# A change to a kernel

A Trainium2 kernel in Tile. Each change is traced through the code before it is run; then its result is given, and at the end why.

## The inputs

From the reference program:

~~~python
D_MODEL = 1024
BATCH = 1
SEQ = 1024
DEPTH = 1
GRID_W = 64
CTX_LEN = 256
N_MIXERS = 3
N_MOD = 6
NORM_EPS = 1e-6
FFN_HIDDEN = ((8 * D_MODEL + 3 * 256 - 1) // (3 * 256)) * 256
S5_GROUP_CH = 16
S5_GROUPS = D_MODEL // S5_GROUP_CH
S5_STATE = 64
SSD_D_INNER = 2 * D_MODEL
SSD_HEADDIM = 64
SSD_HEADS = SSD_D_INNER // SSD_HEADDIM
SSD_GROUPS = 8
SSD_HPG = SSD_HEADS // SSD_GROUPS
SSD_STATE = 128
SSD_CONV = 5
SSD_CHUNK = 128
SSD_BC_DIM = 2 * 2 * SSD_GROUPS * SSD_STATE
SSD_CONV_DIM = SSD_D_INNER + SSD_BC_DIM
SSD_IN_DIM = SSD_D_INNER + SSD_CONV_DIM + 2 * SSD_HEADS
NA_HEADS = 16
NA_HEAD_DIM = D_MODEL // NA_HEADS
NA_ROWS = 8
NA_COLS = 16
N_S5 = (DEPTH + N_MIXERS - 1) // N_MIXERS
N_SSD = (DEPTH + N_MIXERS - 2) // N_MIXERS
N_NA = (DEPTH + N_MIXERS - 3) // N_MIXERS
kernel_name = "hybrid_s5_ssd_natten_prefix_dit"
F32 = jnp.float32
~~~

## The kernel

This version passes the check below. Parts that the changes do not touch are left out, as marked.

~~~python
import math
from contextlib import ExitStack
from itertools import chain
import numpy as np
import concourse.bass as bass
import concourse.tile as tile
from concourse import mybir
F32 = mybir.dt.float32
R32 = mybir.dt.float32r
I32 = mybir.dt.int32
AF = mybir.ActivationFunctionType
OP = mybir.AluOpType
AX = mybir.AxisListType
P = 128
D = 1024
SEQ = 1024
CTX = 256
FH = 2816
NFT = FH // P
T = 8
G = 64
HC = 16
NS = 64
EPS = 1e-6
# ... lines 25 to 33 stand in the diff
TWO_PI_1 = 6.28125
TWO_PI_2 = float(np.float32(2 * math.pi - 6.28125))
TWO_PI_3 = 2 * math.pi - 6.28125 - TWO_PI_2
def s5_ffn_kernel(tc, a, out):
    nc = tc.nc
    V, S, E, PE, SY = nc.vector, nc.scalar, nc.gpsimd, nc.tensor, nc.sync
    ctx = ExitStack()
    with ctx:
        ctx.enter_context(tc.manual_schedule())
        sb = ctx.enter_context(tc.tile_pool(name="sb", bufs=1))
        def region(tag, kb, dt=F32):
            return sb.tile([P, int(kb * 256)], dt, tag=tag, name=tag)
        def view(reg, kb, shape, parts=P):
            off = int(round(kb * 256))
            n = int(np.prod(shape))
            v = reg[:parts, off:off + n]
            if len(shape) > 1:
                names = "abcdef"[:len(shape)]
                v = v.rearrange(f"p ({' '.join(names)}) -> p {' '.join(names)}",
                                **{k: d for k, d in zip(names, shape)})
            return v
        ENG = {"S": S, "V": V, "E": E}
        R0 = region("r0", 7)
        RA = region("ra", 80.5)
        RU = region("ru", 40)
        RC = [region(f"c{i}", 16) for i in range(4)]
        RXa, RXc = region("rxa", 8), region("rxc", 8)
        RW = region("rw", 6)
        def bc(ap, axis, n):
            sh = list(ap.shape)
            sh.insert(axis, n)
            return ap.unsqueeze(axis).to_broadcast(sh)
        def tt(o, x, y, op, eng=V):
            eng.tensor_tensor(out=o, in0=x, in1=y, op=op)
        def stt(o, x, s, y, op0, op1, eng=V):
            eng.scalar_tensor_tensor(out=o, in0=x, scalar=s, in1=y, op0=op0, op1=op1)
        def ts(o, x, s1, op0, s2=None, op1=None, eng=V):
            if op1 is None:
                eng.tensor_scalar(out=o, in0=x, scalar1=s1, scalar2=None, op0=op0)
            else:
                eng.tensor_scalar(out=o, in0=x, scalar1=s1, scalar2=s2, op0=op0, op1=op1)
        MUL, ADD, SUB = OP.mult, OP.add, OP.subtract
        pos = [0.0]
        def small(shape, parts=P):
            v = view(R0, pos[0], shape, parts)
            pos[0] += int(np.prod(shape)) / 256
            assert pos[0] <= 7, pos[0]
            return v
        cpk = small([HC + 3 * P + HC + 4 + T + 16 + 8])
        ident, blk, sel = (cpk[:, HC + i * P:HC + (i + 1) * P] for i in range(3))
        o_ = HC + 3 * P
# ... lines 85 to 91 stand in the diff
        LS = small([2, 3, G])
        KD = small([2, 4, 2, HC])[:, 0]
        scs, sc3 = small([8, 2]), small([8, 3])
        rsb, mod2, epsc = small([P + 32]), small([2, T]), small([2])
        mcol = small([4, T])
        ssq, ss2, rt, rtt = small([T, 4]), small([T]), small([T]), small([T])
        frs = small([T])
        STB = 20.125
        STQ = [view(RA, STB * q + 0.125, [160, 2, 16]) for q in range(4)]
        STE = view(RA, 0, [4, 161, 2, 16]).rearrange("p q c r e -> p c q r e")[:, 1:]
        U = view(RU, 0, [G, 160])
        Y = view(RU, 0, [8, T, P])
        CL = [view(r, 0, [2, 2, 8, T, HC]) for r in RC]
        dr = ctx.enter_context(tc.tile_pool(name="dram", bufs=1, space=bass.MemoryType.DRAM))
        psA = tc.tile_pool(name="psA", bufs=1, space=bass.MemoryType.PSUM, reuse_waits="tile")
        pA = psA.__enter__()
        def pool(name):
            p_ = tc.tile_pool(name=name, bufs=1, space=bass.MemoryType.PSUM, reuse_waits="tile")
            return p_, p_.__enter__()
# ... lines 111 to 115 left out
        psW, pW = pool("psW")
        NW = [4]
        def pw(shape=(4, P)):
            return pW.tile([P] + list(shape), F32, tag="w", name="pw", bufs=NW[0])
        def pv2():
            return pW.tile([P, 2, 512], F32, tag="v", name="pv", bufs=2)
# ... lines 122 to 128 stand in the diff
        SY.dma_start(ctxT, a["ctxT"])
        S.dma_start(cpk, a["cpk"])
        S.dma_start(modb, a["modb"])
        S.dma_start(nrm, a["nrm"])
        BXY = view(RC[0], 0, [2, 2, 2, 16, HC])
        SY.dma_start(BXY[:, 0], a["bxy"][:, 0])
        stage = [[view(r, kb, [2, 512]) for r, kb in ((RC[3], 0), (RC[3], 4), (RC[2], 0), (RC[2], 4), (RC[0], 8), (RC[0], 12),
                                                      (RA, 34), (RA, 38))],
                 [view(RA, 42 + 4 * i, [2, 512]) for i in range(8)]]
        adaw = a["ada_w"]
        def ada1_load(h):
            for k in range(8):
                SY.dma_start(stage[h][k], adaw[k * P:(k + 1) * P, 0:2048].rearrange("p (b n) -> p b n", b=2)[:, :, 512 * h:512 * h + 512])
# ... lines 142 to 144 left out
        def ps_(i):
# ... lines 146 to 160 left out
        for i in range(10):
            src = X[:, 8 * i:8 * i + 8] if i < 8 else ctxT[:, 32 * i - 256:32 * i - 224]
# ... lines 163 to 172 left out
        k2, k1, p1, dt, k4, kp, pp, sp, cs, pr, lrep, limp, r2p, snp, ta_, tb_ = [ps_(i) for i in range(16)]
        k3, r1, pw2, be, al, rp, r2, u2, pw3, sn, q1, q2, tc_, td_ = [t_(i) for i in range(14)]
# ... lines 175 to 253 left out
        def dup(pt, src):
            for d in range(2):
                sl = slice(64 * d, 64 * d + 64)
# ... lines 257 to 270 left out
        S.activation(rsb, rsb, AF.Sqrt, bias=epsc[:, 0:1], scale=1.0 / D)
        LB = view(RC[2], 8, [2, T, P])
# ... lines 273 to 292 left out
        def power8():
            pt = pv2()[:, 0, 0:128].rearrange("p (r q d e) -> p r q d e", r=2, q=8, d=2)
            for gp in range(2):
                for d in range(2):
                    sl = slice(64 * d, 64 * d + 64)
# ... lines 298 to 303 left out
        def powers(*ps_):
            t2 = view(RXc, 3, [G])
            t3 = lbt[:, 448:512]
# ... lines 307 to 332 left out
        def bl_make(hb, o2=None):
# ... lines 334 to 337 left out
            for i in range(2):
                l_ = bc((LBP[hb][:, i] if hb in LBP else LB[:, i, :, es]).rearrange("p s g -> p g s"), 3, HC)
                tt(o2 if i and o2 is not None else bls(hb)[i], bc(BXY[:, b // 2 % 2, i, d, 8 * (b % 2):8 * (b % 2) + 8], 2, T), l_, MUL, E if hb in PMUL else V)
        LBP = {}
        def lb_psum(hb, eng=V):
# ... lines 343 to 347 left out
            src = LB[:, :, :, 64 * d + 8 * b:64 * d + 8 * b + 8]
# ... lines 349 to 357 left out
        def bl_tr(hb, copy=True):
# ... lines 359 to 388 left out
        def mix_cols(h, eng=V):
# ... lines 390 to 405 left out
        def u_lat(b, n0=0):
# ... lines 407 to 418 left out
        def ada_load(m):
            while ada_at[0] < min(64, m):
                i = ada_at[0]
                h, k, b = i // 32, i // 4 % 8, i % 4
                c0 = (2 + b) * D + 512 * h
# ... lines 424 to 452 left out
        pt, w_ = bl_tr(0, copy=False)
# ... lines 454 to 476 left out
        def sums(hb):
            b, d = bd(hb)
            for j in range(2):
                w, pv = Win[hb % 3][:, j], pv2()
                for ri in range(2):
                    for i in range(4):
                        c0 = 160 * (i // 2)
# ... lines 484 to 493 left out
        def rot_ops(dst, src, lq, e0, eng, tmps):
            n, ne = dst.shape[1], dst.shape[3]
            ta, tb = (t[:, :2 * n * ne].rearrange("p (s r e) -> p s r e", r=2, e=ne) for t in tmps)
# ... lines 497 to 530 left out
        def ctx_last():
            ta, tb = (t[:, :128].rearrange("p (q r e) -> p q r e", r=2, q=4) for t in (LTb, tq))
# ... lines 533 to 536 left out
        def cs_load(q, eng=SY):
# ... lines 538 to 541 left out
        MB = view(RXa, 0, [D])
        def cl_ops(q, part, ct, how):
            ri, d = divmod(part, 2)
            def prod(i, o, h=slice(0, 8), eng=E):
                tt(o, bc(Cs[q % 2][:, i, ri, d, h], 2, T),
                   bc(PWF[:, ::1 - 2 * d, i, d, 8 * q + h.start:8 * q + h.stop].rearrange("p t a -> p a t"), 3, HC), MUL, eng)
# ... lines 548 to 655 left out
        KD_ = [dr.tile([P, 4, 15 * HC], F32, tag=f"kd{q}", name=f"kd{q}") for q in range(4)]
# ... lines 657 to 672 left out
        def k_mats(q, hq, kts):
# ... lines 674 to 680 left out
            for g_, a_, kv, ps, tp in tiles:
                l0 = 64 * g_ + HC * (tp[1] // 32)
# ... lines 683 to 692 left out
        def toeplitz(u):
            q, gi = divmod(u, 4)
            rows = KD_[q][32 * gi:32 * gi + HC]
            n = 15 * HC
            src = bass.AP(rows.tensor, rows.offset, [[HC, T], [n, 4 * HC], [1, P]])
# ... lines 698 to 702 left out
        def scan():
            rest = []
# ... lines 705 to 707 left out
            def step(lq, i, o):
                products(st1, st2, STE[:, i], lq)
                tt(STE[:, o], st1, STE[:, o], ADD)
                one()
                tt(STE[:, o], st2, STE[:, o], ADD)
                one()
# ... lines 714 to 718 left out
            for j in range(8):
                for d in range(2):
                    rest.extend(fill_ops(2, d, j))
            for k in range(64, 127):
                step(LQ[0], 31 + k, 32 + k)
            while rest:
                one()
        def fill(q, h, reg, kb):
            tmps = [view(reg, kb + i, [256]) for i in range(2)]
            st, c0 = STQ[q], 32 * h
            for e in (0, 8):
                rot(st[:, 32 + c0:63 + c0:2, :, e:e + 8], st[:, 31 + c0:62 + c0:2, :, e:e + 8], LS[:, 0], 16 * q + e, E, tmps)
        MBd = dr.tile([2, 2, 512], F32, tag="mbd", name="mbd")
        def mod_cols(part):
# ... lines 733 to 740 stand in the diff
                    PE.transpose(pt[:, j], r8[:, j], ident)
                for h in range(2):
                    S.copy(mcol[:, :, 4 * h:4 * h + 4].rearrange("p b j -> p j b"), pt[:, :, h:P:32])
            elif part == 2:
                E.tensor_copy(mod2[:, 0], mcol[:, 1])
                tt(mod2[:, 1], mcol[:, 2], epsc[:, 1:2].to_broadcast([P, T]), ADD, E)
                tt(mod2[:, 1], mod2[:, 1], nrm[:, 1], MUL, E)
        def mod_row(i):
            SY.dma_start(MB, MBd[i:i + 1].rearrange("o h n -> o (h n)").to_broadcast([P, D]))
        def turned(k, half, hs, eng):
            e = 8 * (k % 2) + 4
            n = 128 if half == 2 else 64
            c1 = 94 if half == 0 else 158
            src = STQ[k // 2][:, c1:c1 - n:-1, :, e:e + 4]
# ... lines 755 to 760 left out
        def yview(k, gp):
            return Y[:, k].rearrange("p t (a e h) -> p e a t h", e=2, h=HC)[:, gp]
        def states_mm(k, pts, half, hs, start):
            for a_ in range(4):
                for ri in range(2):
                    for d in range(2):
                        cs_ = slice(64 * (half ^ d), 64 * (half ^ d) + 64)
                        c0 = 31 + 64 * half
# ... lines 769 to 773 left out
        def states_all(k, pts, hs):
            for a_ in range(4):
                for ri in range(2):
                    for d in range(2):
                        for c in range(2):
                            cs_ = slice(64 * c, 64 * c + 64)
# ... lines 780 to 793 left out
        inner = {}
# ... lines 795 to 797 left out
        def run(prog):
            for w in prog.split():
# ... lines 800 to 817 left out
                elif op == "C":
                    q, part = divmod(i, 10)
# ... lines 820 to 831 left out
                elif op == "P":
                    inner[i] = x_mm(i, pw)
                    states_mm(i, inner[i], 0, HSe[i], False)
                elif op == "Q":
                    inner[i] = x_mm(i, pe8)
                    states_all(i, inner[i], HSq[i])
                elif op == "Y":
                    S.copy(yview(i // 2, i % 2), inner[i // 2][i % 2])
                elif op == "N":
                    late[i] = [pe8([4, T, HC]) for _ in range(2)]
                    states_mm(i, late[i], 1, HSl[i], True)
                elif op == "D":
# ... lines 844 to 935 stand in the diff
        psA.__exit__(None, None, None)
# ... lines 937 to 971 stand in the diff
            ts(o, o, 0.68 * 2.0 ** -65, MUL)
            for _ in range(3):
# ... lines 974 to 1041 stand in the diff
            tt(o[1], x, o[0].bitcast(F32), SUB, eng)
        def op_split(ft, j, x):
# ... lines 1044 to 1067 stand in the diff
        def pf(shape):
            return pF.tile([P] + list(shape), F32, tag="dn", name="pd", bufs=4)
        def pu_():
            return pF.tile([P, 512], F32, tag="u", name="pu", bufs=NPU[0])
        def pt_():
            return pF.tile([P, 512], F32, tag="t", name="pt", bufs=2)
# ... lines 1074 to 1080 stand in the diff
            SY.dma_start(w2r[ft % 2], a["w2"][ft * P:(ft + 1) * P])
        def gate2(ft, eng=V):
            tt(w2r[ft % 2], w2r[ft % 2], MB, MUL, eng)
        def load2(ft):
            gate2(ft)
            split(w2r[ft % 2], gb(ft)[2:], E)
        def mm3(pu, wh, wl, bh, bl, start, stop):
# ... lines 1088 to 1096 stand in the diff
            S.copy(gh[:, ns], t)
            tt(gl[:, ns], t, gh[:, ns].bitcast(F32), SUB)
        def up_plain(ft, n, rest, at={}):
            ps_ = []
            for q in range(4):
                j = (0, 2, 1, 3)[q] if n else q
# ... lines 1103 to 1109 stand in the diff
                if q in at:
                    at[q]()
                if n and (ft + 1 < NPL or j < 2):
                    op_split(ft + 1, j, raw[:, j])
                for _ in range(CNT[ft][n][q]):
                    next(rest, None)
# ... lines 1116 to 1126 stand in the diff
        tq_, TSRC = [], [x for s in range(4) for x in ([(6, s)] if s < 2 else []) + [(0, s), (1, s)]]
        def t_next():
            while len(tq_) < 2 and TSRC:
                j, s = TSRC.pop(0)
                tq_.append(pt_())
                S.copy(tq_[-1], f32s(hl(BV[j], s))[0])
            return tq_.pop(0)
        def t3_steps(s, t, eng):
            b12, b22 = (f32s(hl(x, s)) for x in (BV[6], BV[5]))
            a_ = t
            if eng is V:
                a_ = t_next()
            tt(a_, b22[0], b12[0] if a_ is t else a_, SUB, eng)
# ... lines 1140 to 1194 left out
        def down(fts, last, *others):
            for s in range(T):
                for n in range(2):
                    pd = pd_(2 * s + n)
                    x2 = Y[:, 4 * n:4 * n + 4, s]
                    ns = slice(512 * n, 512 * n + 512)
                    cs_ = slice(s * P, s * P + P)
# ... lines 1202 to 1222 left out
        junk2 = view(RXc, 4, [2, 4, P])
        xn = [view(r, kb + 2 * i, [4, P]) for r, kb in ((RU, 32), (RXa, 4)) for i in range(2)]
        def fin_rms(s):
            r = frs[:, s:s + 1]
            tt(r, ssq[:, s, 0:1], ssq[:, s, 1:2], ADD)
            S.activation(r, r, AF.Sqrt, bias=epsc[:, 0:1], scale=1.0 / D)
        def fin_out(s, n):
            r, ks = frs[:, s:s + 1], slice(4 * n, 4 * n + 4)
            o = Y[:, ks, s]
            if n:
                V.reciprocal(r, r)
                stt(o, o, r, NFb[:, ks], MUL, MUL)
            else:
# ... lines 1236 to 1250 stand in the diff
        raw13(2)
        down([0], False, chain(rest, t3_steps(2, tf[3], E), t3_steps(3, tf[4], E)))
        rest = chain(t3_steps(1, tf[0], V), t24_steps(1, tf[0], tf[1], tf[2]), t24_steps(2, tf[3], tf[0], tf[1]),
                     t24_steps(3, tf[4], tf[2], tf[3]), *[t1_steps(s, tf[s % 2], V if s % 2 else E) for s in range(4)])
        load2(1)
        raw2(NPL)
        raw2(NPL + 1)
        up_plain(1, 0, rest)
        up_plain(1, 1, rest)
        psF.__exit__(None, None, None)
        psF = tc.tile_pool(name="psG", bufs=1, space=bass.MemoryType.PSUM, reuse_waits="tile")
        pF = psF.__enter__()
        XT = [pF.tile([P, 2, 512], F32, tag=f"x{i}", name=f"xt{i}") for i in range(2)]
# ... lines 1264 to 1267 left out
        t0, t1, t2, t3 = tmp
# ... lines 1269 to 1331 left out
        def d_mm(i):
# ... lines 1333 to 1335 left out
            for s, pd in d_banks(i, j):
                cs_ = slice(s * P, s * P + P)
                for n, (w, b) in enumerate(((gh, wh), (gh, wl), (gl, wh))):
                    PE.matmul(pd, w[:, cs_], b, start=j in (1, 2, 4) and n == 0, stop=n == 2,
                              skip_group_check=j not in (1, 2, 4))
        def d_adds(i, j):
            k0, s0, op = {1: (0, 0, ADD), 7: (4, 0, SUB), 6: (0, 4, ADD), 5: (4, 4, ADD), 2: (0, 0, ADD), 3: (4, 0, SUB),
# ... lines 1343 to 1357 left out
        def lo(o, x, eng=V):
            tt(o[1], x, o[0].bitcast(F32), SUB, eng)
        def post_u(i, ft, j):
            pu, plain, f = u_bank(i), ft >= NFT - 2, ft % 2 == 0
# ... lines 1362 to 1432 left out
        for i, (kind, ft, j) in enumerate(seq):
# ... lines 1434 to 1445 left out
            if kind == "U":
                if ft == NPL and j < 4:
                    t1_go()
                if (ft, j) in DIFF:
                    to_diff(*DIFF[ft, j])
                if (ft, j) in LAST:
                    k, h = LAST[ft, j]
                    split(WB[k][h], [t[:, 512 * h:512 * h + 512] for t in gb(NFT - 2 + k)[2:]], E)
        SY.dma_start(NFb.rearrange("p k n -> p (k n)"), a["norm_final"].to_broadcast([P, D]))
        down([NFT - 2, NFT - 1], True)
        psF.__exit__(None, None, None)
_SHAPE = (1, SEQ, D)
def layouts(i):
    f = {k: np.asarray(v) for k, v in i.items()}
    c = np.ascontiguousarray
    a = {}
    ident = np.eye(P, dtype=np.float32)
    blk = np.kron(np.eye(8, dtype=np.float32), np.ones((HC, HC), np.float32))
    pat = np.tile(np.eye(HC, dtype=np.float32), (8, 1))
    sg = np.zeros((P, 4), np.float32)
# ... lines 1466 to 1469 left out
    cc = np.stack([f["c"].reshape(8, P), f["c_ctx"].reshape(8, P)]).transpose(2, 1, 0).reshape(P, 16)
    dd = f["s5_d"].reshape(4, 4, 2, 2, HC).transpose(3, 1, 4, 0, 2).reshape(P, 8)
    a["cpk"] = c(np.concatenate([np.zeros((P, HC), np.float32), ident, blk, sel, pat, sg, msk, cc, dd], 1))
    a["modb"] = c(f["ada_b"].reshape(6, 8, P)[:2].transpose(2, 0, 1))
    a["abr"] = c(f["ada_b"].reshape(6, 2, 512)[2:].reshape(8, 512))
    a["nrm"] = c(np.stack([f["norm_mix"].reshape(8, P), f["norm_ffn"].reshape(8, P)]).transpose(2, 0, 1))
    tr = lambda t: t[0].reshape(2, G, NS).transpose(0, 2, 1).reshape(P, G)
    ls = np.broadcast_to(f["s5_log_step"][0].reshape(2, 1, G), (2, NS, G)).reshape(P, G)
    a["lam"] = c(np.stack([tr(f["s5_lam_re"]), tr(f["s5_lam_im"]), ls], 1))
    br, bi = (f[n][0].reshape(P, NS, HC).transpose(1, 0, 2) for n in ("s5_b_re", "s5_b_im"))
    bxy = np.stack([np.concatenate([br, bi]), np.concatenate([bi, br])], 1).reshape(P, 2, 2, 4, 16, HC)
    a["bxy"] = c(bxy.transpose(0, 3, 1, 2, 4, 5))
# ... lines 1482 to 1493 stand in the diff
    a["norm_final"] = c(f["norm_final"].reshape(1, D))
    return a
def kernel(**inputs):
    import concourse.bacc as bacc
    from concourse.bass_utils import run_bass_kernel_spmd
    nc = bacc.Bacc("TRN2", target_bir_lowering=False, num_devices=1, dynamic_dma_scratch_size=8192)
    arrays, aps = {}, {}
    for name, v in layouts(inputs).items():
        arrays[f"in_{name}"] = v
        aps[name] = nc.dram_tensor(f"in_{name}", v.shape, mybir.dt.from_np(v.dtype), kind="ExternalInput").ap()
    out = nc.dram_tensor("out_0", (SEQ, D), F32, kind="ExternalOutput").ap()
# ... lines 1505 to 1508 left out
~~~

## The check

Each version is built for the chip and then run in the instruction-level simulator with its race detector on. The run must end, and the outputs must be finite and agree with the reference within bounds. A version can fail by a data race, a semaphore race, a deadlock, NaN or inf, wrong values, a read of memory that it has not written, or a refusal by the build. The simulator fills memory that was never written with NaN and refuses most reads of bytes that still belong to an earlier tile. Tile gives a tile its slot at its first write; tiles of one tag take their slots in the order in which the code first writes them, while other ready work may be reordered; a deadlock over slots is found when the kernel is built. The race detector takes semaphore waits and drains, with what follows from them, as order. Queue order serves between TensorE's matmuls and transposes, except in the row-tile case below; on another engine it does not order a compute instruction's write after an earlier compute instruction's read, whatever the distance. It also counts as data races, when nothing orders them, two engines on one PSUM bank and 32-partition quadrant, reads included; two matmuls from different row tiles of one tiling mode into one bank and quadrant; and two Pool instructions in which different Q7 cores both read or both write the same 16 partitions, the cores being counted from each operand's start partition. A wait on an engine's compute instruction covers its earlier compute instructions. Most reads of SBUF or PSUM bytes last written under another tensor's name are refused, padding included.

## Change 1, to the kernel above

~~~diff
--- before.py
+++ after.py
@@ -25,9 +25,9 @@
 MAGIC = 12582912.0
 HOWS = "PPPP PPEE PEEE EEEE"
 ZEN = "VVSVSVSV"
-PROG1 = ("A22 B0 A26 C02 G1 A30 A34 C03 A40 K0 A44 A48 C10 K1 L2 A54 G2 C11 A60 F10 C12 F11 C13 T0 T1 T2 T3 A64 M0 M1 K2 R0 P0 Y0 Y1 K3 L3 R1 C20 P1 Y2 Y3 T4 T5 G3 T6 T7 C21 C22 C23 K4 R2 P2 Y4 Y5 K5 R3 P3 Y6 Y7 T8 T9 T10 T11 C30 C31 R4 P4 Y8 Y9 C32 C33 R5 P5 Y10 Y11 M2 m0 F30 F31")
-PROG2 = ("k6 Z0 N0 Z1 Z2 D0 Z3 N1 k7 D1 Z4 H0 H1 K6 N2 D2 H2 K7 T12 T13 T14 T15 N3 Z5 D3 H3 N4 D4 z6 z7 I0 J0 I1 J1 w0 w1 l1 H4 N5 D5 I2 J2 H5 I3 J3 W0 W1 x0 x1 x2 x3"
-         " Q6 H6 I4 J4 Q7 b0 I5 J5 H7 g03 g13 I6 J6 g23 g05 g15 I7 J7 V1 w20 w21 g26 x10 x11 x12 x13")
+PROG1 = ("A22 B0 A26 C02 G1 A30 A34 C03 A40 K0 A44 A48 C10 K1 L2 A54 G2 C11 A60 F10 C12 F11 C13 T0 T1 T2 T3 A64 M0 M1 K2 R0 P0 Y0 Y1 K3 L3 R1 C20 P1 Y2 Y3 T4 T5 G3 T6 T7 C21 C22 C23 K4 R2 P2 Y4 Y5 K5 R3 P3 Y6 Y7 T8 T9 T10 T11 C30 C31 R4 P4 Y8 Y9 C32 C33 R5 P5 Y10 Y11 M2 F30 F31")
+PROG2 = ("k6 Z0 N0 Z1 Z2 D0 Z3 N1 k7 D1 Z4 K6 N2 D2 K7 T12 T13 T14 T15 w0 w1 l0 l1 c0 N3 Z5 D3 N4 D4 z6 z7 I0 J0 I1 J1 N5 D5 I2 J2 I3 J3 W0 W1 n0 n1 a0 a1"
+         " Q6 H6 I4 Q7 b0 c1 I5 H7")
 LOG2E = 1.4426950408889634
 LN2H = 0.693359375
 LN2L = -2.12194440e-4
@@ -85,7 +85,9 @@
         pat, sgn, msk = cpk[:, o_:o_ + HC], cpk[:, o_ + HC:o_ + HC + 4], cpk[:, o_ + HC + 4:o_ + HC + 12]
         sc2 = cpk[:, o_ + HC + 12:o_ + HC + 28].rearrange("p (k r) -> p k r", r=2)
         dcol = cpk[:, o_ + HC + 28:o_ + HC + 36]
-        modb = small([6, T])[:, 0:2]
+        mb6 = small([6, T])
+        modb, bgc = mb6[:, 0:2], mb6[:, 2]
+        ssb = mb6[:, 3:6].rearrange("p a b -> p (a b)")[:, 0:20].rearrange("p (s q) -> p s q", s=4)
         nrm = small([2, T])
         S5 = int(round(pos[0] * 256))
         cols = small([2, 2, G])
@@ -122,7 +124,6 @@
         lamp = view(RA, 0, [3, G])
         SY.dma_start(lamp, a["lam"])
         X, Xc = U[:, :, 32:160], U[:, :, 0:32]
-        xr = a["x"].rearrange("(c s) d -> c s d", s=T)
         for h in range(4):
             SY.dma_start(X[:, 16 * h:16 * h + 16], a["xT"][:, 16 * h:16 * h + 16])
         ctxT = view(RXa, 0, [G, 32])
@@ -733,8 +734,7 @@
             r8 = view(RA, 0, [4, P])
             if part == 0:
                 S.copy(r8, pm.rearrange("p (j n) -> p j n", j=4))
-                for i in range(2):
-                    SY.dma_start(MBd[i], r8[96 * i:96 * i + 2].rearrange("p j n -> p (j n)"))
+                SY.dma_start(MBd[1], r8[96:98].rearrange("p j n -> p (j n)"))
             elif part == 1:
                 pt = pw()
                 for j in range(4):
@@ -844,92 +844,66 @@
                     for gp, po in enumerate(late[i]):
                         tt(yview(i, gp), po, yview(i, gp), ADD)
                 elif op == "H":
-                    if i in late:
-                        S.activation(Y[:, i], Y[:, i], AF.Gelu_apprx_tanh)
-                    else:
-                        for gp in range(2):
-                            S.activation(yview(i, gp), inner[i][gp], AF.Gelu_apprx_tanh)
+                    for gp in range(2):
+                        S.copy(yview(i, gp), inner[i][gp])
                 elif op == "I":
-                    if GH[0] is None:
-                        GH[0] = tuple(view(region(t, 16, R32), 0, [4, 8, P]) for t in ("c1", "c0"))
-                    late[i] = gt_hi(i, 0)
+                    if not YT:
+                        C0.extend(region(t, 16, R32) for t in ("c0", "c1"))
+                        YT.append(view(C0[0], 0, [8, 512]).bitcast(F32))
+                        SL["R11"] = slot(C0[1], 0)
+                    gelu_turn(i, 0)
                 elif op == "J":
-                    gt_lo(i, 0, late[i])
+                    rsplit(SL["R11"], i, YT[0][:, i])
                 elif op == "W":
-                    if not WR:
-                        W0.append(region("c2", 16, R32))
-                        WR.append((view(W0[0], 0, [8 * 256]), view(W0[0], 8, [8 * 256])))
-                    v = slice(1024 * i, 1024 * i + 1024)
-                    split(wr0[i], (WR[0][0][:, v], WR[0][1][:, v]), E, V)
+                    if "L11" not in SL:
+                        C0.append(region("c2", 16, R32))
+                        SL["L11"] = slot(C0[2], 0)
+                    wsplit(SL["L11"], wa, i, V)
                 elif op == "w":
-                    cq, h = divmod(i, 10)
-                    SY.dma_start(wr0[h], a["w_glu"][cq][:, 1024 * h:1024 * h + 1024])
+                    wload(wa, i, 0, 0)
+                elif op == "l":
+                    wload(wb, i, 0, 1)
+                elif op == "c":
+                    wload(wc, i, 1, 1)
+                elif op == "n":
+                    ts(wa[i], wa[i], -1.0, MUL)
+                elif op == "a":
+                    wadd(wa, i, 1, 0)
                 elif op == "b":
-                    SY.dma_start(bglu, a["b_glu"].to_broadcast([P, D]))
-                elif op == "l":
-                    load_glu(i)
-                elif op == "m":
-                    mod_row(0)
-                elif op == "x":
-                    gate(i % 10, slice(4 * (i // 10), 4 * (i // 10) + 4))
-                elif op == "V":
-                    GR.append(region("ra", 80.5, R32))
-                    GH[1] = (view(GR[0], 0, [4, 8, P]), view(GR[0], 16, [4, 8, P]))
-                    WR.extend((view(GR[0], kb, [8 * 256]), view(GR[0], kb + 8, [8 * 256])) for kb in (32, 48, 64))
-                    split(wraw, WR[i], E)
-                elif op == "g":
-                    glu_mm(0, i // 10, range(i % 10 + 1))
+                    SY.dma_start(bgc, a["b_glu"])
         KT = {}
-        late, W0, WR, PZ, GH, GR = {}, [], [], {}, [None, None], []
-        wr0 = [view(RXa, 4, [1024]), view(RW, 0, [1024])]
-        bglu = view(RU, 32, [D])
+        late, C0, YT, SL = {}, [], [], {}
+        wa = [view(RXa, 4, [1024]), view(RW, 0, [1024])]
+        wb = [view(RXc, 4 * i, [1024]) for i in range(2)]
+        wc = [view(RXa, 0, [1024]), view(RU, 32, [1024])]
         wraw = view(RXc, 0, [2048])
-        def load_glu(cq):
-            SY.dma_start(wraw, a["w_glu"][cq])
+        def slot(reg, kb):
+            return [view(reg, kb + 8 * i, [4, 512]) for i in range(2)]
+        def wpart(h, m, i):
+            return a["w_glu"][m, i][:, 1024 * h:1024 * h + 1024]
+        def wload(w, h, m, i):
+            SY.dma_start(w[h], wpart(h, m, i))
+        def wadd(w, h, m, i):
+            E.dma_start(w[h], wpart(h, m, i), accum_op=ADD)
+        def wsplit(sl, w, h, ceng=None):
+            split(w[h], [t[:, 2 * h:2 * h + 2].rearrange("p k n -> p (k n)") for t in sl], E, ceng or S)
+        def rsplit(sl, k, x, eng=V):
+            split(x, [t[:, k] for t in sl], eng)
         def pe8(shape, tag="e", bufs=8):
             return pE.tile([P] + list(shape), F32, tag=tag, name="pe", bufs=bufs)
-        def gt_hi(k, half, eng=S):
-            pt = pe8([4, P])
+        def four(pt, src):
             for i in range(4):
-                PE.transpose(pt[:, i], Y[:, k, 4 * half + i], ident)
-            if eng is S:
-                S.copy(GH[half][0][:, :, k], pt)
-            else:
-                eng.tensor_copy(GH[half][0][:, :, k], pt)
-            return pt
-        def gt_lo(k, half, pt):
-            h_, l_ = GH[half]
-            tt(l_[:, :, k], pt, h_[:, :, k].bitcast(F32), SUB)
-        def gt(k, half):
-            gt_lo(k, half, gt_hi(k, half))
+                PE.transpose(pt[:, i], src(i), ident)
+        def gelu_turn(k, j, pool=pe8):
+            pt = pool([4, P])
+            four(pt, lambda i: Y[:, k, 4 * j + i])
+            S.activation(YT[j][:, k], pt.rearrange("p s c -> p (s c)"), AF.Gelu_apprx_tanh)
         def split(raw, hl, eng=V, ceng=S):
             if ceng is S:
                 S.copy(hl[0], raw)
             else:
                 ceng.tensor_copy(hl[0], raw)
             tt(hl[1], raw, hl[0].bitcast(F32), SUB, eng)
-        def gh_(s):
-            h_, l_ = GH[s // 4]
-            return h_[:, s % 4], l_[:, s % 4]
-        def gate(s, ks):
-            y = Y[:, ks, s]
-            n = y.shape[2] if len(y.shape) == 4 else 0
-            g = MB.rearrange("p (k n) -> p k n", n=P)[:, ks]
-            tt(y, y, bc(g, 2, n) if n else g, MUL, E)
-        def glu_mm(cq, s, ks):
-            wH, wL = (w.rearrange("p (k n) -> p k n", k=8) for w in WR[cq])
-            h_, l_ = gh_(s)
-            new = (cq, s) not in PZ
-            if new:
-                PZ[cq, s] = [pe8([256]), 0]
-            pz, n = PZ[cq, s]
-            for k in ks[n:]:
-                PE.matmul(pz, h_[:, k], wH[:, k], start=n == 0, stop=False)
-                PE.matmul(pz, h_[:, k], wL[:, k], start=False, stop=False)
-                PE.matmul(pz, l_[:, k], wH[:, k], start=False, stop=n == 7)
-                n += 1
-            PZ[cq, s][1] = n
-            return pz
         HOW = [[{"P": PE, "Y": SY, "E": E, "V": V}[c] for c in h] for h in HOWS.split()]
         run(PROG1)
         psW.__exit__(None, None, None)
@@ -937,35 +911,57 @@
         psE = tc.tile_pool(name="psE", bufs=1, space=bass.MemoryType.PSUM, reuse_waits="tile")
         pE = psE.__enter__()
         run(PROG2)
-        W0, GR = W0[0], GR[0]
+        psE.__exit__(None, None, None)
+        psG = tc.tile_pool(name="psH", bufs=1, space=bass.MemoryType.PSUM, reuse_waits="tile")
+        pG = psG.__enter__()
+        GR = region("ra", 80.5, R32)
         X1 = region("c3", 16)
-        xs = [view(X1, 4 * i, [D]) for i in range(4)]
-        for s in range(4):
-            SY.dma_start(xs[s], xr[:, s])
-        TT = [[view(GR, 32 + 16 * i + 8 * j, [4, 4, P]) for j in range(2)] for i in range(3)]
-        def glu_unit(cq, s, *others):
-            def step():
-                for g in others:
-                    next(g, None)
-            cs_ = slice(cq * 256, cq * 256 + 256)
-            pz = glu_mm(cq, s, range(8))
-            step()
-            tt(pz, pz, bglu[:, cs_], ADD)
-            S.activation(pz, pz, AF.Sigmoid)
-            step()
-            y = Y[:, 2 * cq:2 * cq + 2, s]
-            o = pz.rearrange("p (k n) -> p k n", k=2)
-            tt(o, o, y, MUL)
-            tt(y, o, xs[s % 4][:, cs_].rearrange("p (k n) -> p k n", k=2), ADD)
-            step()
-            S.activation(o, y, AF.Square, accum_out=ssq[:, s, cq:cq + 1])
-            step()
-        def gt_steps(k):
-            pt = gt_hi(k, 1)
-            yield
-            yield
-            yield
-            gt_lo(k, 1, pt)
+        YT.append(view(GR, 16, [8, 512]).bitcast(F32))
+        SQR = [slot(GR, 16 * i) for i in range(5)]
+        SL.update(L12=SQR[2], R21=SQR[3], S2=SQR[4], T2=SQR[0], S3=SL["L11"], T3=SL["R11"], L22=SQR[2], T4=SQR[3],
+                  S1=SQR[4], T1=SQR[0], S4=SL["L11"], R22=SL["R11"])
+        GH = [(view(GR, 32, [8, 512]), view(C0[0], 0, [8, 512])), (view(GR, 0, [8, 512]), view(GR, 16, [8, 512]))]
+        def band(k, j):
+            return Y[:, k, 4 * j:4 * j + 4].rearrange("p s n -> p (s n)")
+        A1, A3, U2, U3 = ([band(4 * i + k, j) for k in range(4)] for i, j in ((0, 0), (1, 0), (0, 1), (1, 1)))
+        XA, A2 = (view(X1, 8 * i, [4, 512]) for i in range(2))
+        htmp = [view(RXa, 4, [512]), view(RXa, 6, [512]), R0[:, S5:S5 + 512]]
+        rb = view(RW, 4, [4, P])
+        junk1 = view(RU, 38, [4, P])
+        def pp(shape=(512,)):
+            return pG.tile([P] + list(shape), F32, tag="p", name="pp", bufs=5)
+        def pq(shape=(4, P)):
+            return pG.tile([P] + list(shape), F32, tag="t", name="pq", bufs=2)
+        def pr_(shape=(4, P)):
+            return pG.tile([P] + list(shape), F32, tag="r", name="prb", bufs=1)
+        def prod(pz, l, r, q, start):
+            (lh, ll), (rh, rl) = SL[l], SL[r]
+            cs_ = slice(P * q, P * q + P)
+            for k in range(4):
+                for n, (w, b) in enumerate(((lh, rh), (lh, rl), (ll, rh))):
+                    PE.matmul(pz, w[:, k, cs_], b[:, k], start=start and k + n == 0, stop=k == 3 and n == 2, skip_group_check=not start)
+        def xload(o, i, j):
+            SY.dma_start(o.rearrange("p k (s c) -> p k s c", s=4), a["xt"][:, 4 * i:4 * i + 4, 4 * j:4 * j + 4])
+        def epi(z, k, j, x, eng):
+            y = YT[j][:, k]
+            S.activation(z, z, AF.Sigmoid, bias=bgc[:, k:k + 1])
+            if eng is V:
+                stt(z, z, mcol[:, 0, k:k + 1], y, MUL, MUL)
+                tt(y, z, x[:, k % 4], ADD)
+            else:
+                stt(y, z, mcol[:, 0, k:k + 1], y, MUL, MUL)
+                tt(y, y, x[:, k % 4], ADD, eng)
+        def back(k, j, pool, last=None):
+            pt = pool([4, P])
+            four(pt, lambda i: YT[j][:, k, P * i:P * i + P])
+            if last is not None:
+                S.activation(junk1, pt, AF.Square)
+                V.tensor_reduce(ssb[:, :, last], junk1, AX.X, ADD)
+            S.copy(Y[:, k, 4 * j:4 * j + 4], pt)
+        def squares(i, j):
+            for s in range(4):
+                S.activation(junk1, Y[:, 4 * i:4 * i + 4, 4 * j + s], AF.Square,
+                             accum_out=ssb[:, s, 0:1] if j else ssq[:, s, i:i + 1])
         def rsqrt(o, x, t):
             ts(x, x, 1.0 / D, MUL, EPS, ADD)
             ts(o.bitcast(I32), x.bitcast(I32), 1, OP.logical_shift_right, 0x7fffffff, OP.bitwise_xor)
@@ -974,68 +970,91 @@
                 tt(t, o, o, MUL)
                 stt(t, t, -0.5, x, MUL, MUL)
                 stt(o, t, 1.5, o, ADD, MUL)
-        def rms_steps(s0, s1):
-            sl = slice(s0, s1)
-            yield
-            V.tensor_reduce(ss2[:, sl], ssq[:, sl], AX.X, ADD)
+        def rms(j):
+            sl = slice(4 * j, 4 * j + 4)
+            V.tensor_reduce(ss2[:, sl], ssb if j else ssq[:, sl, 0:2], AX.X, ADD)
             rsqrt(rt[:, sl], ss2[:, sl], rtt[:, sl])
-            yield
-        def h2s(s, tbs, kk, eng=V):
-            if eng is V:
-                ts(tbs[kk], Y[:, 4 * kk:4 * kk + 4, s], rt[:, s:s + 1], MUL)
-            else:
-                tt(tbs[kk], Y[:, 4 * kk:4 * kk + 4, s], bc(rt[:, s:s + 1].to_broadcast([P, P]), 1, 4), MUL, eng)
-        def h2s_steps(s, tbs):
-            for _ in range(3):
-                yield
-            h2s(s, tbs, 0, E)
-            h2s(s, tbs, 1, E)
-        def h2t_steps(s, pool, tbs, kk):
-            h_, l_ = gh_(s)
-            pt, tb, ks = pool([4, P]), tbs[kk], slice(4 * kk, 4 * kk + 4)
+            V.tensor_copy(rb, bc(rt[:, sl], 2, P))
+        RBC = {}
+        def rows(j, pool):
+            RBC[j] = pool([4, P])
             for i in range(4):
-                PE.transpose(pt[:, i], tb[:, i], ident)
-            yield
-            if kk:
-                tb = pt
-            for i in range(4):
-                k = 4 * kk + i
-                if kk:
-                    ts(tb[:, i], pt[:, i], mod2[:, 1, k:k + 1], MUL, mod2[:, 0, k:k + 1], ADD)
-                else:
-                    S.activation(tb[:, i], pt[:, i], AF.Identity, bias=mod2[:, 0, k:k + 1], scale=mod2[:, 1, k:k + 1])
-            yield
-            S.copy(h_[:, ks], tb)
-            yield
-            tt(l_[:, ks], tb, h_[:, ks].bitcast(F32), SUB, V if kk else E)
-        def together(*gens):
-            gens = list(gens)
-            while gens:
-                for g in list(gens):
-                    if next(g, g) is g:
-                        gens.remove(g)
+                PE.matmul(RBC[j][:, i], rb[:, i], ident, start=True, stop=True)
+        def h2t(j, k, eng=E):
+            (h_, l_), t = GH[j], htmp[k % 3]
+            stt(t, YT[j][:, k], mod2[:, 1, k:k + 1], RBC[j].rearrange("p s c -> p (s c)"), MUL, MUL)
+            S.activation(h_[:, k], t, AF.Identity, bias=mod2[:, 0, k:k + 1])
+            stt(l_[:, k], t, mod2[:, 0, k:k + 1], h_[:, k].bitcast(F32), ADD, SUB, eng)
         def raw13(ft, a0=0, a1=4):
             SY.dma_start(wraw[:, 512 * a0:512 * a1], a["w13"][ft].rearrange("p w k n -> p (w k n)")[:, 512 * a0:512 * a1])
-        tba = [[view(RXa, 4 * j + 2 * i, [4, P]) for i in range(2)] for j in range(2)]
-        load_glu(3)
-        for cq in range(4):
-            for s in range(4):
-                k = 4 * cq + s
-                glu_unit(cq, s, *([gt_steps(k)] if cq < 2 else []))
-                if cq < 2 and s % 2:
-                    gate(slice(4, 8), slice(k - 1, k + 1))
-                if cq == 0 and s in (1, 2):
-                    v = slice(1024 * s - 1024, 1024 * s)
-                    split(wr0[s - 1], (WR[2][0][:, v], WR[2][1][:, v]), E)
-                if cq == 1 and s == 1:
-                    split(wraw, WR[3], E)
-                    raw13(0)
-                if cq == 3:
-                    SY.dma_start(xs[s], xr[:, s + 4])
+        def mixed(k):
+            tt(A1[k], YT[1][:, k], YT[0][:, k], SUB)
+        def t2(k):
+            tt(A2[:, k], YT[1][:, 4 + k], A1[k], SUB)
+            rsplit(SL["T2"], k, A2[:, k])
+        def t3(k):
+            tt(A3[k], YT[1][:, 4 + k], YT[1][:, k], SUB)
+            rsplit(SL["T3"], k, A3[k])
+        def t4(k):
+            tt(A2[:, k], A2[:, k], YT[0][:, 4 + k], SUB)
+            rsplit(SL["T4"], k, A2[:, k])
+        def w_on(w, h, src):
+            E.dma_start(w[h], src[h], accum_op=ADD)
+        PZ = []
+        def c11(q):
+            epi(PZ[q], q, 0, XA, V)
+        def c21(q):
+            z = PZ[16 + q]
+            tt(z, U3[q], z, SUB)
+            epi(z, 4 + q, 0, A2, V)
+        def c22(q):
+            z = PZ[20 + q]
+            tt(U2[q], z, U2[q], ADD)
+            tt(z, z, U3[q], ADD)
+            epi(z, 4 + q, 1, XA, E)
+        def c12(q):
+            z = PZ[24 + q]
+            tt(z, U2[q], z, SUB)
+            epi(z, q, 1, A2, E if q < 3 else V)
+        def u2(q):
+            tt(U2[q], PZ[8 + q], U2[q], ADD)
+        def u3(q):
+            tt(U3[q], U2[q], PZ[12 + q], SUB)
+        ORDER = (("L11", "R11"), ("L12", "R21"), ("S2", "T2"), ("S3", "T3"), ("L22", "T4"), ("S1", "T1"), ("S4", "R22"))
+        TODO = """w:L12:0 g:6:0 r:0 r:1
+            w:L12:1 g:7:0 g:0:1 p:0 r:2 x:0
+            g:1:1 g:2:1 p:1 r:3 s:0 s:1 m:0
+            g:3:1 g:4:1 p:2 m:1 m:2 n:0 n:1
+            p:3 g:5:1 g:6:1 m:3 2:0 w:S2:0
+            g:7:1 2:1 w:S2:1 e:0
+            2:2 e:1 f:0 f:1
+            2:3 e:2 w:S3:0 l:0 l:1
+            e:3 w:S3:1 3:0 3:1 x:1
+            u:0 3:2 3:3
+            u:1 4:0 4:1 w:L22:0
+            u:2 4:2 4:3 w:L22:1
+            u:3 x:2 h:0 h:1
+            v:0 1:0 1:1
+            v:1 1:2 1:3
+            v:2 w:S1:0
+            v:3 w:S1:1 b:0:0
+            c:0 b:1:0 5:0 5:1 w:S4:0
+            c:1 b:2:0 5:2 5:3 w:S4:1
+            c:2 b:3:0 q:0:0 R:0
+            c:3 b:4:0 b:5:0 x:3
+            d:0 b:6:0
+            d:1 b:7:0 q:1:0 z:0
+            Z:0 d:2 t:0
+            d:3 t:1 t:2 b:4:1 o:0
+            E:0 t:3 t:4 b:5:1 o:1
+            E:1 t:5 t:6 b:6:1 b:0:1 o:2
+            E:2 t:7 b:7:1 b:1:1 o:3""".splitlines()
+        WS = dict(L12=wb, S2=wc, S3=wa, L22=wc, S1=wc, S4=wb)
+        XL = ((XA, 0, 0), (XA, 1, 1), (A2, 1, 0), (A2, 0, 1))
         NPL = 2
         CNT = (((0, 0, 0, 0), (2, 2, 2, 0)), ((3, 3, 3, 3), (3, 2, 2, 0)))
         raw = wraw.rearrange("p (a n) -> p a n", a=4)
-        ring = [[view(W0, 4 * i + 2 * j, [4, P]) for j in range(2)] for i in range(4)]
+        ring = [[view(GR, 48 + 4 * i + 2 * j, [4, P]) for j in range(2)] for i in range(4)]
         OP_ = {}
         def t_split(o, x, eng):
             S.copy(o[0], x)
@@ -1044,24 +1063,62 @@
             o = ring[(4 * min(ft, NPL) + 7 * max(ft - NPL, 0) + j) % 4]
             OP_[ft, j] = o
             t_split([t.rearrange("p k n -> p (k n)") for t in o], x, E)
-        RMS = {0: (0, 4), 8: (4, 6), 12: (6, 7)}
-        for u in range(16):
-            s, cq = 4 + u // 4, u % 4
-            gens = []
-            if u >= 2:
-                j, kk = (u - 2) // 2, u % 2
-                gens.append(h2t_steps(j, pe8, tba[j % 2], kk))
-            if u in RMS:
-                gens.append(rms_steps(*RMS[u]))
-            if u % 2 == 0 and u < 14:
-                gens.append(h2s_steps(u // 2, tba[u // 2 % 2]))
-            glu_unit(cq, s, *gens)
-            if u == 12:
-                for j in range(4):
-                    op_split(0, j, raw[:, j])
-                raw13(1)
-        together(rms_steps(7, 8))
-        psE.__exit__(None, None, None)
+        def todo(word):
+            op, *v = word.split(":")
+            n = int(v[-1])
+            if op == "w":
+                wsplit(SL[v[0]], WS[v[0]], n)
+            elif op == "g":
+                gelu_turn(int(v[0]), n, pq)
+            elif op == "r":
+                rsplit(SL["R21"], n, YT[0][:, 4 + n])
+            elif op == "p":
+                S.copy(U2[n], PZ[n])
+            elif op == "x":
+                xload(*XL[n])
+            elif op == "s":
+                w_on(wc, n, wa)
+            elif op == "m":
+                mixed(n)
+            elif op == "n":
+                ts(wb[n], wb[n], -1.0, MUL)
+            elif op == "f":
+                w_on(wb, n, wc)
+            elif op == "l":
+                wload(wc, n, 1, 1)
+            elif op == "h":
+                wadd(wc, n, 1, 0)
+            elif op == "1":
+                rsplit(SL["T1"], n, A1[n])
+            elif op == "5":
+                rsplit(SL["R22"], n, YT[1][:, 4 + n])
+            elif op == "b":
+                k = int(v[0])
+                back(k, n, pq, 1 + k if n and k < 4 else None)
+            elif op == "q":
+                squares(int(v[0]), n)
+            elif op == "R":
+                raw13(0)
+            elif op == "z":
+                rms(n)
+            elif op == "Z":
+                rows(n, pr_)
+            elif op == "t":
+                h2t(0, n)
+            elif op == "o":
+                op_split(0, n, raw[:, n])
+            else:
+                {"e": c11, "c": c21, "d": c22, "E": c12, "u": u2, "v": u3, "2": t2, "3": t3, "4": t4}[op](n)
+        for u in range(28):
+            p, q = divmod(u, 4)
+            PZ.append(PZ[q] if p == 1 else pp())
+            prod(PZ[u], *ORDER[p], q, p != 1)
+            for word in TODO[u].split():
+                todo(word)
+        squares(1, 1)
+        c12(3)
+        back(2, 1, pq, 3)
+        psG.__exit__(None, None, None)
         psF = tc.tile_pool(name="psF", bufs=1, space=bass.MemoryType.PSUM, reuse_waits="tile")
         pF = psF.__enter__()
         NPU = [2]
@@ -1074,7 +1131,7 @@
         w2r = [view(RU, 32, [D]), view(RW, 0, [D])]
         tmp = [view(r, kb + 2 * i, [512]) for r, kb in ((RU, 36), (RXa, 4)) for i in range(2)]
         G2 = region("c3", 16, R32)
-        GB = [[view(g, kb + 4 * i, [D]) for i in range(4)] for g, kb in ((G2, 0), (GR, 32))]
+        GB = [[view(g, 4 * i, [D]) for i in range(4)] for g in (G2, C0[1])]
         def gb(ft):
             return GB[ft == NFT - 1]
         def raw2(ft):
@@ -1088,9 +1145,11 @@
             PE.matmul(pu, wh, bh, start=start, stop=False)
             PE.matmul(pu, wh, bl, start=False, stop=False)
             PE.matmul(pu, wl, bh, start=False, stop=stop)
-        def mm4(pu, w, b, start, stop):
+        def mm4(pu, w, b, start, stop, mid=None):
             for k in range(4):
-                mm3(pu, w[0][:, k], w[1][:, k], b[0][:, :, k], b[1][:, :, k], start and k == 0, stop and k == 3)
+                mm3(pu, w[0][:, k], w[1][:, k], b[0][:, k], b[1][:, k], start and k == 0, stop and k == 3)
+                if mid and k == 1:
+                    mid()
         def gate_up(ft, n, t):
             ns = slice(512 * n, 512 * n + 512)
             gh, gl = gb(ft)[:2]
@@ -1103,7 +1162,7 @@
                 w, i = divmod(j, 2)
                 if i == 0:
                     ps_.append(pf([512]) if ft else pu_())
-                mm4(ps_[w], OP_[ft, j], bb_(i, n), i == 0, i == 1)
+                mm4(ps_[w], OP_[ft, j], bb_(i, n), i == 0, i == 1, at.get(q + 0.5))
                 if q == 1 + n:
                     t = tmp[n]
                     S.activation(t, ps_[0], AF.Silu)
@@ -1116,11 +1175,12 @@
             tt(t, ps_[1], t, MUL)
             gate_up(ft, n, t)
         def bb_(i, j):
-            return [t[:, :, 4 * i:4 * i + 4] for t in GH[j]]
+            return [t[:, 4 * i:4 * i + 4] for t in GH[j]]
+        TT = [slot(*x) for x in ((C0[1], 0), (C0[2], 0), (GR, 64))]
         BV = [bb_(0, 0), bb_(1, 0), TT[0], TT[1], TT[2], bb_(1, 1), bb_(0, 1)]
         s5 = R0[:, S5:S5 + 512]
         def hl(x, s):
-            return [t[:, s].rearrange("p k n -> p (k n)") for t in x]
+            return [t[:, s] for t in x]
         tf = [tmp[2], tmp[3], s5, R0[:, 0:512], R0[:, 1028:1540]]
         def f32s(x):
             return [t.bitcast(F32) for t in x]
@@ -1236,15 +1296,14 @@
                 o = xn[s % 4]
                 S.activation(o, o, AF.Copy, scale=r)
             SY.dma_start(out.rearrange("(c s) (k n) -> c s k n", s=T, n=P)[:, s, ks], o)
-        h2s(7, tba[1], 0)
-        h2s(7, tba[1], 1)
         mod_row(1)
         raw2(0)
         raw2(1)
-        pf([512])
-        pt_()
-        rest = iter(())
-        up_plain(0, 0, rest, {2: lambda: together(h2t_steps(7, pf, tba[1], 0), h2t_steps(7, pf, tba[1], 1))})
+        def late_rows():
+            rows(1, pf)
+            for k in range(8):
+                h2t(1, k, V if k % 2 else E)
+        up_plain(0, 0, iter(()), {0: lambda: back(3, 1, pf, 4), 1: lambda: rms(1), 2.5: late_rows})
         load2(0)
         rest = chain(t3_steps(0, tf[0], V), t24_steps(0, tf[0], tf[1], tf[2]))
         up_plain(0, 1, rest)
@@ -1482,12 +1541,12 @@
     cr, ci = (f[n][0].transpose(3, 0, 1, 2).reshape(NS, 2, 4, 8, 2, HC).transpose(4, 0, 2, 1, 3, 5) for n in ("s5_c_re", "s5_c_im"))
     cxy = np.stack([np.stack([cr, ci], 3), np.stack([ci, cr], 3)], 3)
     a["cxy"] = c(cxy.reshape(P, 4, 2, 2, 2, 8, HC))
-    a["x"] = c(f["x"][0])
+    a["xt"] = c(f["x"][0].reshape(P, T, 8, P).transpose(3, 2, 1, 0))
     a["xT"] = c(f["x"].reshape(P, T, G, HC).transpose(1, 3, 2, 0).reshape(P, G, P))
     a["ctxT"] = c(f["ctx"].reshape(32, T, G, HC).transpose(1, 3, 2, 0).reshape(P, G, 32))
     a["ada_w"] = c(f["ada_w"][0])
-    a["w_glu"] = c(f["s5_w_glu"][0].reshape(8, P, 4, 256).transpose(2, 1, 0, 3).reshape(4, P, 2048))
-    a["b_glu"] = c(f["s5_b_glu"])
+    a["w_glu"] = c(f["s5_w_glu"][0].reshape(2, 4, P, 2, 512).transpose(3, 0, 2, 1, 4).reshape(2, 2, P, 2048))
+    a["b_glu"] = c(f["s5_b_glu"].reshape(8, P).T)
     w = np.stack([f["ffn_w1"][0], f["ffn_w3"][0]]).reshape(2, 8, P, NFT, P)
     a["w13"] = c(w.transpose(3, 2, 0, 1, 4))
     a["w2"] = c(f["ffn_w2"][0])
~~~

### Trace

1. Hunks in order.
   - PROG1 drops m0. PROG2 is re-ordered, with new words c, n, a.
   - `modb` becomes part of `mb6`, with `bgc` and `ssb`.
   - `xr` goes. `MBd[0]` is no longer written.
   - H, I, J, W, w, l, b are redefined over c0, c1, c2, RXa, RW, RXc, RU and, for b, R0.
   - psE now ends after PROG2. Pool psH has tags p (5), t (2), r (1).
   - The GLU becomes 28 `prod` units with a TODO list.
   - `rms`, `rows`, `h2t` replace the h2s/h2t generators, and `ring` moves to GR 48.
   - The second 16-unit loop, with its splits and `raw13` call, is removed.
   - GB, TT, `mm4`, `bb_`, `hl` are re-indexed.
   - The start of the FFN calls `back(3, 1, pf, 4)`, `rms(1)`, `late_rows`.
   - Host layouts xt, w_glu, b_glu change.

2. Small region. cpk is 452 floats, `mb6` 48, nrm 16, so S5 = 516, the sum the old code had. `ssb` takes 20 of the last 24 floats of `mb6`. Column 0 comes from `squares(1, 1)` and columns 1 to 4 from `back` with last = 1, 2, 3, 4. All five are written before `rms(1)`, since `back(3, 1, pf, 4)` is hooked at 0 and `rms(1)` at 1. Closed.

3. Are the seven products algebraically right? `n` and `a` make wa = W10-W00, which is -S3. `s` makes wc = W11+W10-W00 = S2. `f` makes wb = S2-W01 = -S4. `l`, `h` reload wc as W11, then W11+W10 = S1. L22 is split in lines 10 and 11, before `h` in line 12. `u3` does `SUB` of PZ[12+q] and `c12` does `SUB` of PZ[24+q], which undoes both negations. T1 = B12-B11, T2 = B22-T1, T3 = B22-B12, T4 = T2-B21, as `mixed`, `t2`, `t3`, `t4` write. The identities hold.

4. PSUM slots in psH: 5+2+1 = 8 banks. Tiles of tag p come from units 0, 1, 2, 3, 8, 9 and on. Unit 9 needs PZ[0], whose last use is e:0 in line 5. Unit 13 needs PZ[8], done at u:0 in line 9. Unit 27 needs PZ[22], done at d:2 in line 23. No slot waits on later code. Does unit 4, with start=False, really add to PZ[0]? The other groups sit in other banks, and the Trainium skill's PSUM page says a matmul without first_mm adds where the bit is set. S reads in `p` do not alter the bits. Closed.

5. Bands of Y as scratch. U2[0] is Y[:,0,4:8]. `g:0:1` reads it in line 1 before `p:0` overwrites it. U2[3] is written by p:3 in line 4, after g:3:1 in line 3. A1[k] follows I0 to I3. `b:4:1` in line 24 overwrites U3[0] after d:0 in line 21, and `b:0:1` in line 26 follows E:0 in line 25. `back(3, 1, ...)` follows `c12(3)`. In order.

6. GR and c-region reuse. L22 in GR 32 ends at unit 19, and h2t(0) writes GR 32 from line 23. T4 in GR 48 ends at unit 19, and `ring` is written from line 24. T1 in GR 0 ends at unit 23, and h2t(1) comes later. `l_` overwrites YT only after `t` has been formed from it. R22 in c1 is read to unit 27, and TT[0] is written afterwards. XA and A2 are reloaded at x:1 (line 8, after e:3), x:2 (12, after T4) and x:3 (20, after c:3). These hold.

7. Early loads w, l, c0 now stand before Z5, z6 and z7. Whether those use RXc or RXa scratch is on left-out lines, so no finding rests on it. `wc[1]` at RU 32 is loaded by c1 only after Q7, clear of U.

8. Operands. Pool gets `tt` and `stt` on SBUF only: `epi` with E adds y and x, and `h2t` on E reads t and h. PSUM inputs go to V or S, one per V instruction. Accumulating DMAs are issued from E, which the Trainium skill's DMA page requires (SWDGE only). Each accumulated buffer has its load, negation or previous use as a tracked predecessor. `rows` computes out[m,n] = rb[n,m] = rt[n], the wanted row broadcast.

9. Layouts. xt[feat, k, s, c] agrees with `xload`. w_glu[m, i] holds output half m and input half i, as `wpart` uses it. b_glu is [128, 8], as `bgc` is. `mm4` with b[:, k] of 512 columns keeps the s, c column order that [:, :, k] gave.

10. The removed loop carried `op_split(0, j, raw[:, j])` for four j and then `raw13(1)` at u == 12. Where do they go? `o:0` to `o:3` in lines 24 to 27 replace the splits, and `R:0` in line 19 calls `raw13(0)` after w:S4:1 has freed wb. Is there a replacement for `raw13(1)`? The TODO list has only `R`, hard-wired to 0. The code after the loop is `squares(1, 1)`, `c12(3)`, `back(2, 1, pq, 3)`, then pool setup, `mod_row(1)`, `raw2(0)`, `raw2(1)`, `up_plain(0, 0, ...)`, `load2(0)`, `up_plain(0, 1, rest)`, `raw13(2)`. None loads w13[1]; `raw2` loads w2.

11. Who reads it? In `up_plain`, `if n and (ft + 1 < NPL or j < 2): op_split(ft + 1, j, raw[:, j])`. With ft = 0, n = 1, NPL = 2, all of j = 0, 2, 1, 3 split `raw` into OP_[1, j]. `raw` views wraw, last filled by `raw13(0)` with w13[0]. Could a left-out generator load it? The unchanged code before had its own `raw13(1)` for this, and the `rest` given to up_plain(0, 1) consists of t3 and t24 steps, which build T operands. So up_plain(1, ·) multiplies by feature tile 0's w1 and w3 where tile 1's belong.

12. Effect. The bytes are written and under the same name, so no read is refused. No race arises, because the dependency on `raw13(0)` is tracked. Hidden units 128 to 255 repeat units 0 to 127 and then meet w2 rows 128 to 255 through `load2(1)`. 128 of 2816 hidden units are wrong in every token, an error of roughly sqrt(2·128/2816), about 30 percent of the FFN contribution before gating, far above rounding.

13. Forecast: the GLU rewrite traces clean in algebra, slots and aliasing, except for the hidden scratch of step 7. The lost `raw13(1)` acts on every schedule and gives finite, wrong output. A build refusal or a clobbered scratch is only possible. Wrong values is the expected first failure.

Verdict before the run: it gives wrong values (chance of passing: 6 in 100).

### Result

The version was refused by the build.

~~~text
ValueError: I-3973: Engine Pool is invalid for TensorScalarPtr instruction. Must be DVE. A scalar_tensor_tensor runs only on the Vector engine (DVE), and the compiler refuses the program. Use nc.vector.scalar_tensor_tensor
  line 1117, in s5_ffn_kernel: todo(word)
  line 1107, in todo: h2t(0, n)
  line 987, in h2t: stt(l_[:, k], t, mod2[:, 0, k:k + 1], h_[:, k].bitcast(F32), ADD, SUB, eng)
  line 69, in stt: eng.scalar_tensor_tensor(out=o, in0=x, scalar=s, in1=y, op0=op0, op1=op1)
~~~

## Trying a fix

The build refuses `scalar_tensor_tensor` on Pool. Its chain is `todo` to `h2t(0, n)` to the last `stt` in `h2t`, whose `eng` defaults to E, added by the change. Step 8 passed that operand placement and missed the engine rule. The word `t:0` reaches it first; `late_rows` would hit it again for even k. The `stt` calls in `epi` name no engine, so they run on V, and only a `tt` goes to E there. A repair can form `l_` on V, from the same `t`, bias and `h_`, in both callers; V already makes `t`, so changing `h2t` itself covers all sixteen calls. Separately, steps 10 and 11 hold: `raw13(1)` is gone. It must follow `o:3`, the last split of tile 0, and precede `up_plain(0, 1, rest)`, so it goes after the 28 units.

~~~diff
--- before.py
+++ after.py
@@ -981,9 +981,9 @@
             for i in range(4):
                 PE.matmul(RBC[j][:, i], rb[:, i], ident, start=True, stop=True)
-        def h2t(j, k, eng=E):
+        def h2t(j, k):
             (h_, l_), t = GH[j], htmp[k % 3]
             stt(t, YT[j][:, k], mod2[:, 1, k:k + 1], RBC[j].rearrange("p s c -> p (s c)"), MUL, MUL)
             S.activation(h_[:, k], t, AF.Identity, bias=mod2[:, 0, k:k + 1])
-            stt(l_[:, k], t, mod2[:, 0, k:k + 1], h_[:, k].bitcast(F32), ADD, SUB, eng)
+            stt(l_[:, k], t, mod2[:, 0, k:k + 1], h_[:, k].bitcast(F32), ADD, SUB)
         def raw13(ft, a0=0, a1=4):
             SY.dma_start(wraw[:, 512 * a0:512 * a1], a["w13"][ft].rearrange("p w k n -> p (w k n)")[:, 512 * a0:512 * a1])
@@ -1117,4 +1117,5 @@
                 todo(word)
         squares(1, 1)
+        raw13(1)
         c12(3)
         back(2, 1, pq, 3)
@@ -1303,5 +1304,5 @@
             rows(1, pf)
             for k in range(8):
-                h2t(1, k, V if k % 2 else E)
+                h2t(1, k)
         up_plain(0, 0, iter(()), {0: lambda: back(3, 1, pf, 4), 1: lambda: rms(1), 2.5: late_rows})
         load2(0)
~~~

Every `scalar_tensor_tensor` printed in the changed part now runs on V, and `wraw` holds w13[1] when `up_plain(0, 1, rest)` splits it. No buffer or PSUM tile is added; V waits for S between the two `stt` calls of one k, and S waits on nothing later. The main risk is what the refusal hid: the early loads into RXa and RXc before Z5, z6 and z7, whose scratch is on left-out lines, and slots of the FFN pool. Chance of passing: 66 in 100.

The patched version was refused by the build.

~~~text
DOES NOT COMPILE: [INTERNAL_ERROR] [NCC_INLA001] Unhandled exception with message: === BIR verification failed ===
Reason: Instruction output is consumed by FP32r matmult I-3487 but is not rounded to FP32r
Instruction: I-3421
Opcode: Activation
Instruction Source: (Activation: I-3421)Source Kernel "kernel:"File "kernel.py",line 900
Output index: 0
Argument AP:
Access Pattern: [[20608,128],[1,512]]
Offset: 4096
Memory Location: {ra_3368}@SB<0,15488>(128x82432)#Internal DebugInfo: <ra_3368||[128, 20608]>
[cut]
~~~

### A second try, on top of the first

The first fault is gone: the program is now emitted whole, and BIR verification shows a fault the refusal hid. The activation in `gelu_turn` writes plain F32 at element 4096 of `ra`, which is `YT[1][:, 0]`, at `g:0:1`. Matmult I-3487 reads FP32r from `ra`. Recounting instructions from I-3421 leads to about the first matmult of unit 4, on L12 and R21 at GR 32 and 48, which do not overlap those bytes. So the verifier apparently judges the whole tensor; the rest of the message is cut. The change set it off with `bitcast(F32)` views in GR and in c0, whose l_ part has the same slip. Rounding YT would lose bits, so YT, XA and A2 need tiles of their own that are F32 throughout, and every split operand an R32 one.

~~~diff
--- before.py
+++ after.py
@@ -849,6 +849,6 @@
                 elif op == "I":
                     if not YT:
-                        C0.extend(region(t, 16, R32) for t in ("c0", "c1"))
-                        YT.append(view(C0[0], 0, [8, 512]).bitcast(F32))
+                        C0.extend((region("c0", 16), region("c1", 16, R32)))
+                        YT.append(view(C0[0], 0, [8, 512]))
                         SL["R11"] = slot(C0[1], 0)
                     gelu_turn(i, 0)
@@ -916,14 +916,14 @@
         pG = psG.__enter__()
         GR = region("ra", 80.5, R32)
-        X1 = region("c3", 16)
-        YT.append(view(GR, 16, [8, 512]).bitcast(F32))
+        X1, X2 = region("c3", 16), region("c2", 16)
+        YT.append(view(X1, 0, [8, 512]))
         SQR = [slot(GR, 16 * i) for i in range(5)]
-        SL.update(L12=SQR[2], R21=SQR[3], S2=SQR[4], T2=SQR[0], S3=SL["L11"], T3=SL["R11"], L22=SQR[2], T4=SQR[3],
-                  S1=SQR[4], T1=SQR[0], S4=SL["L11"], R22=SL["R11"])
-        GH = [(view(GR, 32, [8, 512]), view(C0[0], 0, [8, 512])), (view(GR, 0, [8, 512]), view(GR, 16, [8, 512]))]
+        SL.update(L12=SQR[2], R21=SQR[3], S2=SQR[4], T2=SQR[0], S3=SQR[1], T3=SL["R11"], L22=SQR[2], T4=SQR[3],
+                  S1=SQR[4], T1=SQR[0], S4=SQR[1], R22=SL["R11"])
+        GH = [(view(GR, 32, [8, 512]), view(GR, 64, [8, 512])), (view(GR, 0, [8, 512]), view(GR, 16, [8, 512]))]
         def band(k, j):
             return Y[:, k, 4 * j:4 * j + 4].rearrange("p s n -> p (s n)")
         A1, A3, U2, U3 = ([band(4 * i + k, j) for k in range(4)] for i, j in ((0, 0), (1, 0), (0, 1), (1, 1)))
-        XA, A2 = (view(X1, 8 * i, [4, 512]) for i in range(2))
+        XA, A2 = (view(X2, 8 * i, [4, 512]) for i in range(2))
         htmp = [view(RXa, 4, [512]), view(RXa, 6, [512]), R0[:, S5:S5 + 512]]
         rb = view(RW, 4, [4, P])
@@ -1023,7 +1023,7 @@
         ORDER = (("L11", "R11"), ("L12", "R21"), ("S2", "T2"), ("S3", "T3"), ("L22", "T4"), ("S1", "T1"), ("S4", "R22"))
         TODO = """w:L12:0 g:6:0 r:0 r:1
-            w:L12:1 g:7:0 g:0:1 p:0 r:2 x:0
+            w:L12:1 g:7:0 g:0:1 p:0 r:2
             g:1:1 g:2:1 p:1 r:3 s:0 s:1 m:0
-            g:3:1 g:4:1 p:2 m:1 m:2 n:0 n:1
+            g:3:1 g:4:1 p:2 m:1 m:2 n:0 n:1 x:0
             p:3 g:5:1 g:6:1 m:3 2:0 w:S2:0
             g:7:1 2:1 w:S2:1 e:0
@@ -1178,5 +1178,5 @@
         def bb_(i, j):
             return [t[:, 4 * i:4 * i + 4] for t in GH[j]]
-        TT = [slot(*x) for x in ((C0[1], 0), (C0[2], 0), (GR, 64))]
+        TT = [slot(x, 0) for x in (C0[1], region("c2", 16, R32), region("c0", 16, R32))]
         BV = [bb_(0, 0), bb_(1, 0), TT[0], TT[1], TT[2], bb_(1, 1), bb_(0, 1)]
         s5 = R0[:, S5:S5 + 512]
~~~

No SBUF is added. L11 in c2 is last read by unit 3, so `x:0` waits for line 3; S3 and S4 take the freed GR 16. GR 64 is free after unit 23, before `t:0`, so it holds the l_ part of `GH[0]`, and the T matrices return to c2 and c0 once A2 and `YT[0]` are done. No printed F32 write reaches an R32 tile now. The risks are left-out lines that view GR, and the scratch of step 7. Chance of passing: 62 in 100.

The patched version passed the check.

The pass confirms that the Pool refusal and the FP32r refusal are gone; the patched version was not run on a chip. The second patch lifts the second refusal by separating F32 tiles from R32 ones, and the verifier's whole-tensor rule stays an inference. By the printed offsets and order no FP32r matmult read the unrounded bytes of `YT`, so for that refusal the patch may satisfy only the verifier. The patches give up Pool's share of the l_ work, the l_ parts of `GH[0]` and `GH[1]` written over `YT[0]` and `YT[1]`, and the earlier `x:0`. For the first refusal, `tt` with a broadcast bias could perhaps have kept Pool. No run tested `raw13(1)` alone.

## Why change 1 failed

The deciding rule of the first refusal comes from the message: the fused instruction exists only on the Vector engine, wherever its operands lie. Before the change the low part came from a plain `tt`, which Pool has.

The second rule also comes from a message: data that an FP32r matmult consumes must be written rounded to FP32r. Its reach over a whole tile is inferred. The removed `gt_hi`, `gt_lo` and h2t code, and `split`, which stays, wrote their matmult operands into R32 views, and `xs` lay in c3, an F32 region. So no printed line before the change wrote plain F32 into these R32 tiles.

On a chip. The build refuses this version, so no program exists and nothing reaches a chip.

The trace in hindsight. Step 8 went wrong. It wrote "Pool gets `tt` and `stt` on SBUF only" and cited "`h2t` on E reads t and h". It checked where the operands live and took for granted that the instruction exists on Pool.

Following `eng` through the helpers would have isolated one new form: every other `stt` call printed in the change takes the default `V`. The removed `h2s` used `tt` with a broadcast scalar when the engine was not `V`. These lines mark the call as unusual; they do not state the rule, which the message supplies.

Step 6 followed the lifetimes in GR and the c regions but not their dtypes. The `bitcast(F32)` on both parts of `YT` was the printed sign that unrounded data would share a tile with matmult operands.

Step 13 called a build refusal "only possible", although two were certain at build time and precede any value.

Steps 10 to 12 found a further fault, the lost `raw13(1)`. Its effect was not run, since no version without it got past the build. The patched version restores the call.

To carry over. When a change passes an engine argument into a helper that wraps one instruction, check that this engine has the instruction at all, before checking operand memory; a `scalar_tensor_tensor` must be on the Vector engine. Follow default arguments too, since here `eng=E` chose the engine. When a region is reused, check its dtype along with its lifetime: data that an FP32r matmult consumes must be written rounded, and since the verifier appears to judge a whole tile, plain F32 data in such a tile may be refused even where the bytes do not overlap.
